# A change to a kernel

A Trainium2 kernel in raw Bass. Each change is traced through the code before it is run; then its result is given, and at the end why.

## The inputs

From the reference program:

~~~python
D_MODEL = 2048
BATCH = 1
SEQ = 256
DEPTH = 1
HEAD_DIM = 128
D_MIX = D_MODEL
GLA_HEADS = D_MIX // 2 // HEAD_DIM
GLA_DK = HEAD_DIM // 2
GLA_DV = HEAD_DIM
GLA_RANK = 16
GLA_TAU = 16.0
GLA_CHUNK = 64
FOX_HEADS = D_MIX // 4 // HEAD_DIM
FOX_BLOCK = 128
MEM_HEADS = 4
MEM_TOKENS = 256
N_OUT_HEADS = GLA_HEADS + FOX_HEADS + MEM_HEADS
D_FF = 4 * D_MODEL
EPS = 1e-6
N_MEM = 256
NSA_HEADS = 16
NSA_GROUPS = 4
NSA_HPG = NSA_HEADS // NSA_GROUPS
HEAD_DIM_2 = 64
NSA_WIDTH = NSA_HEADS * HEAD_DIM_2
KV_WIDTH = NSA_GROUPS * HEAD_DIM_2
CMP_LEN = 32
CMP_STRIDE = 16
CMP_HID = 2 * HEAD_DIM_2
SEL_BLK = 64
SEL_TOPN = 16
WIN = 512
Q_BLK = 128
FORCE_SCORE = 1e4
POOL_WINDOWS = (2, 4, 8, 16)
POOL_GROUPS = 4
POOL_WIDTH = D_MODEL // 2
POOL_GW = POOL_WIDTH // POOL_GROUPS
REL_BUCKETS = 32
REL_MAX_DIST = 2048
X_HEADS = 4
X_HEAD_DIM = 128
X_WIDTH = X_HEADS * X_HEAD_DIM
D_FF_2 = -(-8 * D_MODEL // (3 * 256)) * 256
_drawn_inputs = setup_inputs
def setup_inputs(seed=0):
    out = dict(first_inputs(seed))
    for name, value in second_inputs(seed + 1).items():
        if name != "x":
            out[name + "_2"] = value
    return out
def setup_inputs(seed=0):
    import zlib
    import numpy as np
    out = dict(_drawn_inputs(seed))
    spreads = {}
    factors = {'fox_q_norm_g': 8.0,
     'fox_k_norm_g': 8.0,
     'mem_norm_g': 6.809,
     'mem_q_norm_g': 8.0,
     'mem_k_norm_g': 8.0,
     'out_norm_g': 4.692,
     'mlp_norm_g': 2.924,
     'ln_ffn_post_2': 12.813,
     'cmp_pe_2': 16.68,
     'rel_bias_2': 7.553,
     'ln_mix_pre_2': 8.0,
     'ln_mix_post_2': 8.0,
     'ln_x_pre_2': 8.0,
     'ln_x_post_2': 8.0,
     'ln_mem_2': 8.0,
     'ln_ffn_pre_2': 3.119,
     'pool_scale_2': 8.0}
    for name, (base, spread) in spreads.items():
        noise = np.random.default_rng([zlib.crc32(name.encode()), seed]).standard_normal(out[name].shape)
        drawn = base * np.exp(spread * noise) if base else spread * noise
        out[name] = __import__('jax').numpy.asarray(drawn.astype(out[name].dtype))
    for name, factor in factors.items():
        out[name] = (out[name] * factor).astype(out[name].dtype)
    return out
~~~

## The kernel

This version passes the check below. Parts that the changes do not touch are left out, as marked.

~~~python
from contextlib import ExitStack
import numpy as np
import concourse.bass as bass
from concourse import mybir
F32 = mybir.dt.float32
F32R = mybir.dt.float32r
U32 = mybir.dt.uint32
BF16 = mybir.dt.bfloat16
ACT = mybir.ActivationFunctionType
ALU = mybir.AluOpType
AX = mybir.AxisListType.X
P = 128
S = 256
SB = S // P
D = 2048
KB = D // P
NT = 512
CK = 4
SLOTS = 4
EPS = 1e-6
# ... lines 21 to 49 left out
G_ATTN, G_MEM, G_MLP, G_MIX, G_X, G_MEM2, G_FFN, G_OUT = (16 * n for n in range(8))
B_GLA, G_FQ, G_FK, G_MQ, G_MK, G_POOL = 0, 4, 5, 6, 7, 8
def shape_constants():
    j, i = np.arange(P)[:, None], np.arange(P)[None, :]
    ident = (j == i).astype(np.float32)
# ... lines 55 to 77 left out
C_ID, C_BLK = 0, P
C_PART = C_BLK + 8
C_MASK = C_PART + 8
# ... lines 81 to 83 left out
def hybrid_blocks_kernel(nc, a, c_base, c_bands, out):
    es = ExitStack()
    with es:
# ... lines 87 to 96 left out
        def sem(name):
            return es.enter_context(nc.semaphore(name))
        raw = sb("raw", [P, SLOTS, CK, NT])
        whi = sb("whi", [P, 4, 2, NT], F32R)
        wlo = sb("wlo", [P, 4, 2, NT], F32R)
        xhi = sb("xhi", [P, KB, S], F32R)
        xlo = sb("xlo", [P, KB, S], F32R)
# ... lines 104 to 113 left out
        gain_t, gain2_t = gains[:, 0:P], gains[:, P:P + 16]
# ... lines 115 to 117 left out
        ybuf = sb("ybuf", [P, SB, D], at=proj_at)
# ... lines 119 to 123 left out
        post_gain = sb("post_gain", [P, D], at=proj_at + 16384)
# ... lines 125 to 204 left out
        junk2 = sb("junk2", [P, SB * NT], at=base_at + 4 * C_MASK)
# ... lines 206 to 208 left out
        ident = base[:, C_ID:C_ID + P]
        blkmask = base[:, C_BLK:C_BLK + 8]
        ps_a = es.enter_context(nc.psum_tensor("ps_a", [P, 4 * NT], F32))
        ps_b = es.enter_context(nc.psum_tensor("ps_b", [P, 4 * NT], F32))
        def bank(n):
            t = ps_a if n < 4 else ps_b
            return t[:, (n % 4) * NT:(n % 4 + 1) * NT]
        def walked(v):
            return v.rearrange("p (s n) -> p n s", s=2)
        def columns(n):
            return bank(n).rearrange("p (n s) -> p s n", s=2)
        def streams(v):
            return v.rearrange("p (s n) -> p s n", s=2)
        gates = proj2[:, :, NGL:NU]
        w_loaded = [sem(f"w_loaded{i}") for i in range(SLOTS)]
        cw1_loaded = [sem(f"cw1_loaded{i}") for i in range(2)]
        band_loaded, wpool_loaded = sem("band_loaded"), sem("wpool_loaded")
        hi_done, lo_done, pe_half, evicted = sem("hi_done"), sem("lo_done"), sem("pe_half"), sem("evicted")
        ld = {n: sem(f"ld_{n}") for n in ("ident", "gains", "base", "gw2", "bias", "cmp", "gain", "first", "second")}
        gain_sb, table_in = sem("gain_sb"), sem("table_in")
        feature_squared, feature_summed = sem("feature_squared"), sem("feature_summed")
        first_flat = sem("first_flat")
        flat_hi, flat_lo = sem("flat_hi"), sem("flat_lo")
        flat_loaded = [[sem(f"{n}_flat{j}") for j in range(4)] for n in ("mem", "x")] + [[sem("mem2_flat")] * 4]
        tail_sb, tail_ps = sem("tail_turning"), sem("tail_turned")
        n_sq, n_var, n_std, n_rstd = sem("norm_sq"), sem("norm_var"), sem("norm_std"), sem("norm_rstd")
        t_ps, t_y, t_hi, t_lo = sem("t_ps"), sem("t_y"), sem("t_hi"), sem("t_lo")
        dve_order, act_order = sem("dve_order"), sem("act_order")
        post_sq, post_var, post_std, post_done = sem("post_sq"), sem("post_var"), sem("post_std"), sem("post_done")
        a_tps, a_tsb = sem("att_tps"), sem("att_tsb")
        a_log, a_max, a_exp, a_pps, a_psb, a_o = (
            sem(n) for n in ("att_logits", "att_max", "att_exp", "att_pps", "att_psb", "att_o"))
        gla = {n: sem("gla_" + n) for n in ("turned", "gates", "logs", "d", "e", "q", "k", "zero",
                                            "tsb", "s", "att", "o", "sq", "rstd", "over", "mixed")}
        GAPS_TURNED, GATE_PRODUCT, QK_TURNED = 1, 2, 3
        GA_COPIED, FOX_Z, GLA_MIN, FOX_MIN, FOX_SUMS, GLA_SUMS = 1, 2, 3, 4, 5, 6
        hn = {n: sem("headnorm_" + n) for n in ("sq", "var", "std", "rstd", "rows")}
        hd = {n: sem("heads_" + n) for n in ("rows", "rowed", "logits", "max", "exp", "turned", "pt", "out", "copied", "sq", "rstd",
# ... lines 247 to 253 stand in the diff
        nb = {n: sem("branch_" + n) for n in ("logits", "max", "exp", "scaled", "pt", "pt_act", "pt_dve", "pv", "y", "hi", "lo")}
        merge_gate, y1_done = sem("merge_gate"), sem("y1_done")
        xa = {n: sem("xattn_" + n) for n in ("scaled", "values", "hi", "lo")}
        silu_done = sem("silu_done")
        stored = sem("stored")
        seg = {}
        at_c, at_q, at_t = 0, 0, 0
        q_after = []
        for name, tiles, chunks in (("memkv", 2, 4), ("in1", 1, 4), ("tail1", 1, 1), ("in1b", T1 - 1, 4), ("wout", 4, 4),
                                    ("mlp", 16, 8), ("in2", T2 - 1, 4), ("tail2", 1, 1), ("in2b", 1, 4), ("br", 8, 2),
                                    ("mixo", 4, 4), ("xk", 1, 4), ("xq", 1, 4), ("xv", 1, 4), ("xo", 4, 1), ("ffn", 11, 12)):
# ... lines 265 to 269 left out
            if name not in ("mlp", "ffn"):
# ... lines 271 to 288 left out
        def _(sp):
            def load(c, src, dst=None, i=None, chunks=0):
                more = 0 if i is None else i
                if c >= SLOTS:
                    sp.wait_ge(lo_done, q_after[c - SLOTS] + more * (2 * chunks))
# ... lines 294 to 297 left out
            def linear(name, first, last, kchunks=4):
                c0 = seg[name][0]
                for t in range(first, last):
                    for k in range(kchunks):
                        load(c0 + t * kchunks + k, rows(w1[name], k * CK * P, CK * P, t * NT))
# ... lines 303 to 353 left out
            sp.wait_ge(pe_half, seg["in2"][1] + 4)
# ... lines 355 to 393 left out
            for b in range(SB):
                for t in range(4):
                    sp.wait_ge(post_done, 16 + 4 * b + t + 1)
# ... lines 397 to 400 left out
        s_pp = small[:, 8:16]
        s_psq, s_pvar, s_pstd, s_prstd = (small[:, 88 + 2 * n:90 + 2 * n] for n in range(4))
# ... lines 403 to 432 left out
        norm_loaded = [None] + [sem(f"{n}_loaded") for n in ("x", "mem2")]
        QUADS = {}
        at = 0
        for name, kb in (("n3", 16), ("n4", 16), ("y1", 16), ("n5", 16), ("n6", 16)):
            QUADS[name] = (at, SB * kb // 4)
# ... lines 438 to 443 stand in the diff
            for j in range(groups):
                if j + 1 < groups:
                    group(j + 1)
                for k in range(2 * j, 2 * j + 2):
                    if k < halves:
# ... lines 449 to 452 left out
        def _(act):
            order = [0]
            def link(ins):
                order[0] += 1
                ins.then_inc(act_order, 1)
                act.wait_ge(act_order, order[0])
# ... lines 459 to 463 left out
            act.dma_start(base[:, 0:P], c_base[:, 0:P]).then_inc(ld["ident"], 16)
            def hi(q, i=None, halves=0, chunk=None, kn_=None):
                c = chunk
                more = 0 if i is None else i
                if q == 0:
                    act.wait_ge(ld["first"], 16)
                elif q == 2:
                    act.wait_ge(ld["second"], 16)
                else:
                    act.wait_ge(w_loaded[c % SLOTS], 16 * (loads_before(c) + 1) + more * (16 * halves // 8))
                if q >= 4:
                    act.wait_ge(pe_half, q - 3 + more * halves)
                j = q % 2
                if kn_ is None:
                    return copy(whi[:, q % 4], raw[:, c % SLOTS, 2 * j:2 * j + 2]).then_inc(hi_done, 1)
                n = kn_ * KB // 2
                return copy(whi[:, q % 4].rearrange("p k n -> p (k n)")[:, 0:n],
                            raw[:, c % SLOTS].rearrange("p k n -> p (k n)")[:, j * n:(j + 1) * n]).then_inc(hi_done, 1)
            def evict(t, q_end, dst, n, func=ACT.Copy):
                act.wait_ge(pe_half, q_end)
# ... lines 484 to 488 left out
            def post_squares(t, q_end):
                act.wait_ge(pe_half, q_end)
                if post_tile[0]:
                    act.wait_ge(post_sq, SB * post_tile[0])
                for b in range(SB):
                    nc.scalar.activation(junk2[:, b * NT:(b + 1) * NT], bank(2 * (t % 2) + b), ACT.Square,
                                               accum_out=s_pp[:, 4 * b + post_tile[0] % 4:4 * b + post_tile[0] % 4 + 1]
                                               ).then_inc(post_sq, 1)
                post_tile[0] += 1
# ... lines 498 to 500 left out
            def linear(name, first, last, out_of=None, kchunks=4, opened=0, behind={}, late=3):
                c0, q0, t0 = seg[name]
                n = 2 * kchunks
                pend = []
                for k in range(first * n, last * n):
                    if k >= opened:
                        hi(q0 + k, chunk=c0 + k // 2)
                    if k in behind:
                        behind[k]()
                    if out_of is not None:
                        if (k + 1) % n == 0:
                            pend.append((k + late, k // n))
                        if pend and pend[0][0] <= k:
                            _, t = pend.pop(0)
                            out_of(t, t0 + t, q0 + (t + 1) * n)
                def rest():
                    for _, t in pend:
                        out_of(t, t0 + t, q0 + (t + 1) * n)
                return rest
            def looped(name, pairs):
                c0, q0, _ = seg[name]
# ... lines 522 to 530 left out
            def square_sums(n):
# ... lines 532 to 537 left out
                else:
                    act.wait_ge(post_done, 8 * (n - 4))
# ... lines 540 to 547 left out
                nc.scalar.activation(s_std, s_var, ACT.Sqrt).then_inc(n_std, 1)
            def ahead_of(name):
                c0, q0, _ = seg[name]
                for k in range(2):
                    hi(q0 + k, chunk=c0)
            def hi_group(quads, j, x):
                t0 = QUADS[quads][0]
                for k in range(2 * j, 2 * j + 2):
                    b, kb = quad_dst(quads, k)
                    act.wait_ge(t_y, t0 + k + 1)
                    copy(x[:, kb:kb + 4, b * P:(b + 1) * P],
                         stage_t[:, (t0 + k) % 2].rearrange("p (k n) -> p k n", n=P)).then_inc(t_hi, 1)
            def enter(quads, name, free=None, halves=8, first=None, early=False, ahead_=3):
                c0, q0, _ = seg[name]
# ... lines 562 to 582 left out
            def q_end(name):
                names = list(seg)
                return seg[names[names.index(name) + 1]][1]
            def post_norm(n):
                act.wait_ge(post_var, n + 1)
                nc.scalar.activation(s_pstd, s_pvar, ACT.Sqrt).then_inc(post_std, 1)
            def load_post_gain(name):
                act.dma_start(post_gain[:], a[name][0:1, :].to_broadcast([P, D])).then_inc(ld["gain"], 16)
            def some(name, first, last):
                c0, q0, _ = seg[name]
                for k in range(first, last):
                    hi(q0 + k, chunk=c0 + k // 2)
            def flat_pair(n, j):
                src, g, x, _ = FLAT[n]
# ... lines 597 to 633 left out
            def exps(ps):
                for half_ in range(2):
                    act.wait_ge(a_max, half_ + 1)
                    for y in range(4 * half_, 4 * half_ + 4):
                        ins = nc.scalar.activation(pr[:, y], ps[:, y * S:(y + 1) * S], ACT.Exp, bias=s_neg[:, y:y + 1],
                                                   accum_out=s_sum[:, y:y + 1])
# ... lines 640 to 771 left out
            def out_hi(first):
                act.wait_ge(o_ps, first // 4 + 1)
                for kb in range(first, first + 4):
                    ins = nc.scalar.activation(ohi[:, kb], ps_b[:, (kb % 8) * S:(kb % 8 + 1) * S], ACT.Copy,
                                               scale=gain_t[:, G_OUT + kb:G_OUT + kb + 1])
# ... lines 777 to 799 left out
            c0, q0, _ = seg["mlp"]
# ... lines 801 to 815 left out
            def up_hi(g, i=None, base_=0, to=None, ps=None):
# ... lines 817 to 819 left out
                ps = ps_b[:, 1024:2048] if ps is None else ps
# ... lines 821 to 860 left out
            def sparse(n):
# ... lines 862 to 870 left out
                if n == 32:
                    act.wait_ge(ns["zero"], 1)
                    act.wait_ge(ns["hid"], 1)
                    for kv in range(2):
                        r = slice(kv * HD2, kv * HD2 + NSA_G * N_CMP)
                        nc.scalar.activation(hidt[r], bank(6)[r, 0:P], ACT.Gelu_apprx_tanh).then_inc(ns["gelu"], 1)
                if n == 46:
                    act.wait_ge(ns["t1"], 1)
                    for m in range(2):
                        nc.scalar.activation(nqt[:, 4 * m:4 * m + 4].rearrange("p x s -> p (x s)"), ps_b[:, m * 1024:(m + 1) * 1024],
                                             ACT.Copy, scale=HD2 ** -0.5).then_inc(ns["t1s"], 1)
# ... lines 882 to 908 left out
            def branch_split(g):
                act.wait_ge(pe_half, seg["in2b"][1] + g + 1)
# ... lines 911 to 916 left out
                copy(xhi[:, 2 * g:2 * g + 2], src).then_inc(nb["hi"], 1)
# ... lines 918 to 921 left out
            c0, q0, _ = seg["in2"]
# ... lines 923 to 933 left out
            c0, q0, _ = seg["br"]
# ... lines 935 to 938 left out
            act.wait_ge(pe_half, q_end("br") - 4)
# ... lines 940 to 943 left out
            act.wait_ge(pe_half, q_end("br"))
# ... lines 945 to 964 left out
            evict(seg["xk"][2], q_end("xk"), lambda b: xkv[:, b, 0:512], 4)
            act.wait_ge(post_done, 8)
# ... lines 967 to 971 left out
            evict(seg["xq"][2], q_end("xq"), lambda b: qx[:, b], 5)
# ... lines 973 to 976 left out
            ahead_of("xo")
            load_sqrt()
            probs(ps_b)
            act.wait_ge(pe_half, q_end("xv"))
            nc.scalar.activation(streams(xkv[:, 0, 512:1024]), columns(2 * (seg["xv"][2] % 2)), ACT.Copy, scale=s_rstd2[:, 0:1]
                                 ).then_inc(evicted, 1)
# ... lines 983 to 1001 stand in the diff
            c0, q0, _ = seg["ffn"]
            ng = D_FF2 // NT
            gbase, sbase = D_FF // NT, 2 * (D_FF // NT)
            def gate_rows(g, i=None):
                more = 0 if i is None else i
                q = q0 + 8 if g == 0 else q0 + 24 + 24 * (g - 1)
                act.wait_ge(pe_half, q + more * 24)
# ... lines 1009 to 1012 left out
                for b in range(SB):
                    nc.scalar.activation(streams(g_row[:, b]), columns(b), ACT.Silu, scale=s_rstd[:, b:b + 1]).then_inc(silu_done, 1)
            for k in range(8, 16):
                hi(q0 + k, chunk=c0 + k // 2)
                if k == 10:
                    gate_rows(0)
            for k in range(16, 32):
                hi(q0 + k, chunk=c0 + k // 2)
# ... lines 1021 to 1023 left out
            with act.Fori(0, ng - 2) as i:
                for k in range(24):
                    hi(q0 + 32 + k, i=i, halves=24, chunk=c0 + 16 + k // 2)
# ... lines 1027 to 1030 left out
            def last_hi(k):
                q, c = q0 + k0 + 8 + k, c0 + (k0 + 8 + k) // 2
                act.wait_ge(w_loaded[c % SLOTS], 16 * (loads_before(c) + 1))
                act.wait_ge(pe_half, q0 + k0 if k < 4 else q - 7)
                to = whi_last[:, k] if k < 4 else whi[:, q % 4]
                copy(to, raw[:, c % SLOTS, 2 * (k % 2):2 * (k % 2) + 2]).then_inc(hi_done, 1)
            for k in range(8):
                hi(q0 + k0 + k, chunk=c0 + (k0 + k) // 2)
            last_hi(0)
            up_hi(ng - 1, base_=gbase, to=uhi2, ps=ps_a[:, 0:1024])
            for k in range(1, 8):
                last_hi(k)
            load_sqrt()
# ... lines 1044 to 1055 stand in the diff
            def load_rows(n, rows_, src):
                for j in range(4):
                    c = slice(j * NT, (j + 1) * NT)
                    pool.dma_start(rows_[:, :, c], a[src][0].rearrange("(b p) d -> p b d", p=P)[:, :, c]).then_inc(norm_loaded[n], 16)
            def load_flat(n, src):
                for j in range(4):
                    c = slice(4 * j, 4 * j + 4)
# ... lines 1063 to 1067 left out
            pool.wait_ge(pe_half, 8)
            load_rows(1, h, "x")
            pool.wait_ge(pe_half, 16)
# ... lines 1071 to 1088 left out
            def distance(l):
# ... lines 1090 to 1095 left out
                G.tensor_tensor(ge[:, l % 2].rearrange("p x (m t) -> p (x m) t", t=2 * w), v,
                                v[:, :, w - 1:w].to_broadcast([P, 4 * S // (2 * w), 2 * w]), ALU.subtract).then_inc(gla["d"], 1)
# ... lines 1098 to 1126 left out
            pool.wait_ge(t_ps, sum(QUADS["y1"]))
# ... lines 1128 to 1131 left out
        def _(dve):
            order = [0]
            V = nc.vector
            def link(ins):
                order[0] += 1
                ins.then_inc(dve_order, 1)
                dve.wait_ge(dve_order, order[0])
            def lo(q, i=None, halves=0, chunk=None, kn_=None):
                more = 0 if i is None else i
                dve.wait_ge(hi_done, q + 1 + more * halves)
                j, c = q % 2, chunk
                if kn_ is None:
                    return V.tensor_tensor(wlo[:, q % 4], raw[:, c % SLOTS, 2 * j:2 * j + 2], whi[:, q % 4].bitcast(F32),
                                           ALU.subtract).then_inc(lo_done, 1)
                n = kn_ * KB // 2
                return V.tensor_tensor(wlo[:, q % 4].rearrange("p k n -> p (k n)")[:, 0:n],
                                       raw[:, c % SLOTS].rearrange("p k n -> p (k n)")[:, j * n:(j + 1) * n],
                                       whi[:, q % 4].rearrange("p k n -> p (k n)")[:, 0:n].bitcast(F32),
                                       ALU.subtract).then_inc(lo_done, 1)
            def q_end(name):
                names = list(seg)
                return seg[names[names.index(name) + 1]][1]
            def linear(name, first, last, evict=None, kchunks=4, opened=0, behind={}, late=3):
# ... lines 1155 to 1157 left out
                for k in range(first * n, last * n):
# ... lines 1159 to 1162 left out
                    if evict is not None:
                        if (k + 1) % n == 0:
                            pend.append((k + late, k // n))
                        if pend and pend[0][0] <= k:
                            _, t = pend.pop(0)
                            dve.wait_ge(pe_half, q0 + (t + 1) * n)
# ... lines 1169 to 1174 left out
            def looped(name, pairs, odd, proj):
# ... lines 1176 to 1194 left out
                last = 2 * pairs - 1
# ... lines 1196 to 1224 left out
            def ahead_of(name):
                c0, q0, _ = seg[name]
                for k in range(2):
                    lo(q0 + k, chunk=c0)
            def turned_rows(quads, j, gain):
                t0 = QUADS[quads][0]
                for k in range(2 * j, 2 * j + 2):
                    b, kb = quad_dst(quads, k)
                    dve.wait_ge(t_ps, t0 + k + 1)
                    if t0 + k >= 2:
                        dve.wait_ge(t_lo, t0 + k - 1)
                    ps = bank(4 + (t0 + k + 2) % 4)
                    if gain is None:
                        ins = V.tensor_copy(stage_t[:, (t0 + k) % 2], ps)
                    else:
                        ins = V.tensor_tensor(stage_t[:, (t0 + k) % 2].rearrange("p (k n) -> p k n", n=P),
                                              ps.rearrange("p (k n) -> p k n", n=P),
                                              gain[:, kb:kb + 4].unsqueeze(2).to_broadcast([P, 4, P]), ALU.mult)
                    ins.then_inc(t_y, 1)
            def lo_group(quads, j, x, low):
                t0 = QUADS[quads][0]
                for k in range(2 * j, 2 * j + 2):
                    b, kb = quad_dst(quads, k)
                    dve.wait_ge(t_hi, t0 + k + 1)
                    V.tensor_tensor(low[:, kb:kb + 4, b * P:(b + 1) * P],
                                    stage_t[:, (t0 + k) % 2].rearrange("p (k n) -> p k n", n=P),
                                    x[:, kb:kb + 4, b * P:(b + 1) * P].bitcast(F32), ALU.subtract).then_inc(t_lo, 1)
            def enter(quads, name, gain=None, halves=8, first=None, rows_of=None, late=False,
                      early=False, ahead_=3):
                c0, q0, _ = seg[name]
# ... lines 1255 to 1293 left out
            def post_rows(pairs):
                for t, b in pairs:
                    c = slice(t * NT, (t + 1) * NT)
                    V.scalar_tensor_tensor(h[:, b, c], ybuf[:, b, c], s_prstd[:, b:b + 1], h[:, b, c], ALU.mult,
                                           ALU.add).then_inc(post_done, 1)
            def post_group(j):
                post_rows([(j, b) for b in range(SB)])
            def post_norm(n):
                dve.wait_ge(post_sq, SB * 4 * (n + 1))
                link(V.reduce_sum(s_psq, s_pp.rearrange("p (b t) -> p b t", t=4), axis=AX))
                V.tensor_scalar(s_pvar, s_psq, 1.0 / D, EPS, ALU.mult, ALU.add).then_inc(post_var, 1)
                dve.wait_ge(post_std, n + 1)
                link(V.reciprocal(s_prstd, s_pstd))
# ... lines 1307 to 1311 left out
            def some(name, first, last):
                c0, q0, _ = seg[name]
                for k in range(first, last):
                    lo(q0 + k, chunk=c0 + k // 2)
# ... lines 1316 to 1696 left out
            def branch_maxima(x):
                for t in range(2):
                    dve.wait_ge(nb["logits"], 2 * x + t + 1)
                    for r in range(2):
                        for b in range(SB):
                            y = branch_row(x, t, r, b)
                            ins = V.tensor_tensor_reduce(branch_prob(t, r, b), branch_logits(t, r, b),
                                                         bias[:, 2 * x + t, (0 if b else P):S], 1.0, 3 * NEG, ALU.add, ALU.max,
                                                         accum_out=s_bmax[:, y:y + 1])
# ... lines 1706 to 1818 left out
            def branch_split(g):
                dve.wait_ge(nb["hi"], g + 1)
                src = att_o[:, 2 * g:2 * g + 2] if g < 4 else yt[g // 2 - 2][:, 2 * (g % 2):2 * (g % 2) + 2]
                V.tensor_tensor(xlo[:, 2 * g:2 * g + 2], src, xhi[:, 2 * g:2 * g + 2].bitcast(F32), ALU.subtract).then_inc(nb["lo"], 1)
            for n in range(8, LAST2):
                lo(q0 + n, chunk=c0 + n // 2)
                if n % 8 == 2:
                    dve.wait_ge(pe_half, q0 + n - 2)
# ... lines 1827 to 1833 left out
            dve.wait_ge(pe_half, qt_)
            in2_out(T2 - 2, tt - 1)
            for k in range(8):
                lo(qb + k, chunk=cb + k // 2)
                sparse(LAST2 + 2 + k)
                if k == 2:
                    dve.wait_ge(pe_half, qt_ + 2)
                    V.tensor_copy(stage_t[0:TAIL2, 0, 0:S], bank(2 * (tt % 2))[0:TAIL2, 0:S]).then_inc(tail_sb, 1)
# ... lines 1842 to 1849 left out
            c0, q0, _ = seg["br"]
            for k in range(4):
                lo(q0 + k, chunk=c0 + k // 2)
                if k == 2:
                    dve.wait_ge(pe_half, qb + 8)
# ... lines 1855 to 1875 left out
            dve.wait_ge(pe_half, q_end("br") - 4)
# ... lines 1877 to 1885 left out
            dve.wait_ge(pe_half, q_end("br"))
# ... lines 1887 to 1925 left out
            link(V.reciprocal(s_co, s_sum))
# ... lines 1927 to 1929 left out
            ahead_of("xo")
            turned_probs(ps_b)
            dve.wait_ge(pe_half, q_end("xv"))
            V.tensor_scalar(streams(xkv[:, 1, 512:1024]), columns(2 * (seg["xv"][2] % 2) + 1), s_rstd2[:, 1:2], None, ALU.mult
                            ).then_inc(xa["values"], 1)
            for k in range(2):
                dve.wait_ge(xa["hi"], k + 1)
# ... lines 1937 to 1958 stand in the diff
            ng = D_FF2 // NT
            def up_rows(g, i=None):
                more = 0 if i is None else i
                q = q0 + 16 if g == 0 else q0 + 32 + 24 * (g - 1)
                dve.wait_ge(pe_half, q + more * 24)
                dve.wait_ge(silu_done, sbase + 2 * g + 2 + more * 2)
                dve.wait_ge(u_tps, gbase + g + more)
                for b in range(SB):
                    ins = V.scalar_tensor_tensor(streams(u_row[:, b]), columns(2 + b), s_rstd[:, b:b + 1], streams(g_row[:, b]), ALU.mult, ALU.mult)
                ins.then_inc(u_row_done, 1)
            for k in range(8, 32):
                lo(q0 + k, chunk=c0 + k // 2)
# ... lines 1971 to 1974 left out
            for k in range(24):
                lo(q0 + 32 + k, chunk=c0 + 16 + k // 2)
                if k == 2:
                    up_rows(1)
                if k in (4, 6, 8, 10):
                    down_add(ybuf, k // 2 - 2, q0 + 32 + k - 2, first=True, banks=4)
                if k == 18:
                    up_lo(1, base_=gbase)
            with dve.Fori(1, ng - 2) as i:
                for k in range(24):
                    lo(q0 + 32 + k, i, 24, chunk=c0 + 16 + k // 2)
                    if k == 2:
                        up_rows(1, i)
                    if k in (4, 6, 8, 10):
                        t = k // 2 - 2
                        down_add(ybuf, t, q0 + 32 + k - 2, i, 24, n0=dbase + t - 3, banks=4)
                    if k == 18:
                        up_lo(1, i, gbase)
            k0 = 32 + 24 * (ng - 2)
            def last_lo(k):
                q, c = q0 + k0 + 8 + k, c0 + (k0 + 8 + k) // 2
                dve.wait_ge(hi_done, q + 1)
# ... lines 1997 to 2014 stand in the diff
                    V.scalar_tensor_tensor(h[:, b, c], gained[:, b, c], s_prstd[:, b:b + 1], h[:, b, c], ALU.mult,
                                           ALU.add).then_inc(post_done, 1)
            for k in range(16):
                if k < 8:
                    lo(q0 + k0 + k, chunk=c0 + (k0 + k) // 2)
                else:
# ... lines 2021 to 2023 left out
                if k in (4, 6, 8):
                    t = k // 2 - 2
                    down_add(ybuf, t, q0 + k0 + k - 2, n0=dbase + 4 * (ng - 2) + t - 3, banks=4)
                if k == 10:
                    down_add(ybuf, 3, q0 + k0 + 8, n0=dbase + 4 * (ng - 2), banks=4)
                if k == 8:
                    up_lo(ng - 1, base_=gbase, pair=(uhi2, ulo2), ps=ps_a[:, 0:1024])
# ... lines 2031 to 2047 left out
        def _(pe):
            mm = nc.tensor.matmul
            def half(q, banks, kbs, first, last, i=None, halves=0, xh=None, xl=None):
                xh, xl = (xhi, xlo) if xh is None else (xh, xl)
                more = 0 if i is None else i
                pe.wait_ge(lo_done, q + 1 + more * halves)
                w0, w1_ = whi[:, q % 4], wlo[:, q % 4]
                for j, kb in enumerate(kbs):
                    for b in range(SB):
                        o = bank(banks[b])
                        low = xl[kb // 8] if isinstance(xl, tuple) else xl
                        x0, x1 = xh[:, kb, b * P:(b + 1) * P], low[:, kb, b * P:(b + 1) * P]
                        m0, m1 = walked(w0[:, j]), walked(w1_[:, j])
                        mm(o, x0, m0, start=first and j == 0, stop=False)
                        mm(o, x0, m1, start=False, stop=False)
                        ins = mm(o, x1, m0, start=False, stop=last and j == len(kbs) - 1)
                ins.then_inc(pe_half, 1)
            def free(t, i=None, tiles=0):
                if t >= 2:
                    pe.wait_ge(evicted, t - 1 + (0 if i is None else i * tiles))
            def tile(name, t, kchunks=4, kb0=0, i=None, tiles=0, halves=0, ahead=None, behind={}, x=(None, None)):
                c0, q0, t0 = seg[name]
                g = t0 + t
                free(g, i, tiles)
                n = 2 * kchunks
                for k in range(n):
                    if k == n - 2 and ahead is not None:
                        ahead()
                    half(q0 + t * n + k, (2 * (g % 2), 2 * (g % 2) + 1), (kb0 + 2 * k, kb0 + 2 * k + 1), k == 0, k == n - 1,
                         i=i, halves=halves, xh=x[0], xl=x[1])
                    if k in behind:
                        behind[k]()
# ... lines 2080 to 2084 left out
            def tail(name, n, halves=range(2)):
# ... lines 2086 to 2089 left out
                for k in halves:
                    q = q0 + k
                    pe.wait_ge(lo_done, q + 1)
                    w0, w1_ = (w[:, q % 4].rearrange("p k n -> p (k n)")[:, 0:8 * n].rearrange("p (k n) -> p k n", n=n) for w in (whi, wlo))
                    for j in range(8):
                        x0, x1 = xhi[:, 8 * k + j], xlo[:, 8 * k + j]
# ... lines 2096 to 2098 left out
                    ins.then_inc(pe_half, 1)
# ... lines 2100 to 2105 left out
            def turn_group(quads, src, ready, j):
                t0 = QUADS[quads][0]
                ready(j)
                for k in range(2 * j, 2 * j + 2):
                    b, kb = quad_dst(quads, k)
                    if t0 + k >= 4:
                        pe.wait_ge(t_y, t0 + k - 3)
                    o = bank(4 + (t0 + k + 2) % 4)
                    for m in range(4):
                        ins = nc.tensor.transpose(o[:, m * P:(m + 1) * P], src[:, b, (kb + m) * P:(kb + m + 1) * P], ident)
                    ins.then_inc(t_ps, 1)
# ... lines 2117 to 2192 left out
            def head_weigh(m, src, v):
                pe.wait_ge(hd["pt"], 2 * m)
                for y in range(8):
                    last = 0 if m == 1 and y % 2 == 0 else 1
# ... lines 2197 to 2536 left out
            def split_done(j):
                pe.wait_ge(nb["lo"], j + 1)
# ... lines 2539 to 2574 left out
            def residual_rows(j):
                pe.wait_ge(post_done, 2 * (j + 1))
# ... lines 2577 to 2580 left out
            for k in range(8):
                if k % 2 == 0:
                    pe.wait_ge(t_lo, QUADS["n5"][0] + k + 2)
                half(q0 + k, (2 * (t0 % 2), 2 * (t0 % 2) + 1), (2 * k, 2 * k + 1), k == 0, k == 7)
# ... lines 2585 to 2592 left out
            pe.wait_ge(evicted, seg["xo"][2])
            pe.wait_ge(xa["values"], 1)
            for hh in range(4):
                for k in range(SB):
                    ins = mm(ps_b[:, hh * S:(hh + 1) * S], xkv[:, k, 512 + hh * HD:512 + (hh + 1) * HD], pt[:, 2 * hh:2 * hh + 2, k],
                             start=k == 0, stop=k == 1)
                if hh % 2:
                    ins.then_inc(a_o, 1)
            c0, q0, t0 = seg["xo"]
            free(t0)
# ... lines 2603 to 2623 stand in the diff
            ng = D_FF2 // NT
            up_tile(q0 + 8, banks=(2, 3))
            pe.wait_ge(silu_done, sbase + 2)
            up_tile(q0 + 16, between=None)
            pe.wait_ge(u_row_done, gbase + 1)
            u_transposes(0, base_=gbase)
# ... lines 2630 to 2649 left out
            for t in range(4):
                if t == 2:
                    u_transposes(ng - 1, base_=gbase, ps=ps_a[:, 0:1024])
# ... lines 2653 to 2655 left out
            for b in range(SB):
                if b:
                    pe.wait_ge(d_add, dbase + 4 * (ng - 1))
                for t in range(4):
                    o = bank((2, 3, 0, 1)[t] if b == 0 else 4 + t)
                    for k in range(2 * t, 2 * t + 2):
                        q = q0 + k0 + 8 + k
                        pe.wait_ge(lo_done, q + 1)
                        w0, w1_ = (whi_last[:, k], wlo_last[:, k]) if k < 4 else (whi[:, q % 4], wlo[:, q % 4])
                        for j in range(2):
                            kb = 2 * (k % 2) + j
                            x0, x1 = uhi2[:, kb, b * P:(b + 1) * P], ulo2[:, kb, b * P:(b + 1) * P]
                            m0, m1 = walked(w0[:, j]), walked(w1_[:, j])
# ... lines 2669 to 2675 stand in the diff
_GAINS = ["attn_norm_g", "mem_norm_g", "mlp_norm_g", "ln_mix_pre_2", "ln_x_pre_2", "ln_mem_2", "ln_ffn_pre_2", "out_norm_g",
          "gla_a_b", "fox_q_norm_g", "fox_k_norm_g", "mem_q_norm_g", "mem_k_norm_g", "pool_scale_2"]
def laid_out(inputs, index):
    flat = {n + "_t": np.asarray(inputs[n])[0].reshape(S, KB, P).transpose(2, 1, 0) for n in ("x", "mem", "mem_2")}
    flat["gains_t"] = np.concatenate([np.asarray(inputs[n]).reshape(-1, P) for n in _GAINS]).T
    table = np.concatenate([np.asarray(inputs["rel_bias_2"])[HEAD_ORDER], np.full((NSA_H, 1), NEG, np.float32)], 1)
# ... lines 2682 to 2713 left out
~~~

## The check

Each version is built for the chip and then run in the instruction-level simulator with its race detector on. The run must end, and the outputs must be finite and agree with the reference within bounds. A version can fail by a data race, a semaphore race, a deadlock, NaN or inf, wrong values, a read of memory that it has not written, or a refusal by the build. The simulator fills memory that was never written with NaN and refuses most reads of bytes that still belong to an earlier tile.

## Change 1, to the kernel above

~~~diff
--- before.py
+++ after.py
@@ -247,7 +247,7 @@
                                              "over", "mixed")}
         o_ps, o_hi, o_lo = sem("o_turned"), sem("o_hi"), sem("o_lo")
         u_row_done, u_tps, u_hi, u_lo, d_add = sem("u_row"), sem("u_tps"), sem("u_hi"), sem("u_lo"), sem("down_added")
-        last_half, last_add = sem("last_half"), sem("last_added")
+        row_tile, row_taken = sem("row_tile"), sem("row_taken")
         ns = {n: sem("nsa_" + n) for n in ("dup", "tk", "xpe", "zero", "t2", "t2s", "hid", "gelu", "hidt", "hidr", "kv", "kvs", "t1", "t1s",
                                            "log", "sub", "exp", "gate", "p", "pps", "psb", "oc", "cmp", "yps", "ysb", "pool",
                                            "pooled")}
@@ -438,6 +438,11 @@
             at += SB * kb // 4
         def quad_dst(name, k):
             return k % SB, 4 * (k // SB)
+        ROW_QUADS = ((0, 0), (0, 1), (1, 0), (1, 1), (0, 2), (1, 2), (0, 3), (1, 3))
+        def row_quad(k):
+            b, j = ROW_QUADS[k]
+            bank_ = bank(4 + (QUADS["n6"][0] + k + 2) % 4)
+            return [(4 * j + m, slice(b * P, (b + 1) * P), bank_[:, m * P:(m + 1) * P]) for m in range(4)]
         FLAT = ((mem_t, G_MEM, x2hi, x2lo), (x_t, G_ATTN, xhi, xlo), (mem2_t, G_MEM2, x2hi, x2lo))
         def opening(groups, halves, group, half_):
             group(0)
@@ -983,19 +988,46 @@
             for k in range(2):
                 act.wait_ge(a_o, 1 + k)
                 copy(xhi[:, 2 * k:2 * k + 2], bank(4 + k).rearrange("p (k n) -> p k n", n=S)).then_inc(xa["hi"], 1)
-            rest_xo = linear("xo", 0, 4, lambda t, tile, q: post_squares(tile, q), kchunks=1, opened=2, late=2)
-            c0, q0, _ = seg["ffn"]
-            for k in range(2):
-                hi(q0 + k, chunk=c0 + k // 2)
-            rest_xo()
-            post_norm(1)
-            for j in range(4):
-                if j == 0:
-                    act.wait_ge(pe_half, q_end("xo"))
-                hi_group("n6", j, xhi)
-                if j < 3:
-                    for k in range(2 * j + 2, 2 * j + 4):
-                        hi(q0 + k, chunk=c0 + k // 2)
+            some("xo", 2, 4)
+            _, qx_, tx = seg["xo"]
+            post_squares(tx, qx_ + 2)
+            some("xo", 4, 8)
+            post_squares(tx + 1, qx_ + 4)
+            def row_squares_of(b, t):
+                if b:
+                    act.wait_ge(pe_half, qx_ + 2 * t + 2)
+                else:
+                    act.wait_ge(row_tile, t - 1)
+                act.wait_ge(post_sq, 8 + 4 + 2 * b + t - 2)
+                nc.scalar.activation(junk2[:, b * NT:(b + 1) * NT], bank(2 * (t % 2) + b), ACT.Square,
+                                     accum_out=s_pp[:, 4 * b + t:4 * b + t + 1]).then_inc(post_sq, 1)
+            def row_root(b):
+                act.wait_ge(post_var, 2 + b)
+                nc.scalar.activation(s_pstd[:, b:b + 1], s_pvar[:, b:b + 1], ACT.Sqrt).then_inc(post_std, 1)
+            def row_hi(k):
+                act.wait_ge(t_ps, QUADS["n6"][0] + k + 1)
+                if k == 0:
+                    act.wait_ge(pe_half, qx_ + 4)
+                for kb, r, ps in row_quad(k):
+                    ins = nc.scalar.activation(xhi[:, kb, r], ps, ACT.Copy, scale=gain_t[:, G_FFN + kb:G_FFN + kb + 1])
+                ins.then_inc(t_hi, 1)
+            row_squares_of(0, 2)
+            row_squares_of(0, 3)
+            row_root(0)
+            some("ffn", 0, 1)
+            row_hi(0)
+            some("ffn", 1, 2)
+            row_hi(1)
+            row_squares_of(1, 2)
+            some("ffn", 2, 3)
+            row_squares_of(1, 3)
+            row_root(1)
+            some("ffn", 3, 4)
+            row_hi(2)
+            row_hi(3)
+            for k in range(4, 8):
+                some("ffn", k, k + 1)
+                row_hi(k)
             square_sums(6)
             act.wait_ge(post_done, 16)
             load_post_gain("ln_ffn_post_2")
@@ -1044,12 +1076,12 @@
             for b in range(SB):
                 for t in range(4):
                     n = 4 * b + t
-                    act.wait_ge(last_add, n + 1)
+                    act.wait_ge(row_taken, 1 + n + 1)
                     if n > 1:
                         act.wait_ge(post_sq, 16 + n - 1)
                     nc.scalar.activation(junk2[:, (n % 2) * NT:(n % 2 + 1) * NT], ybuf[:, b, t * NT:(t + 1) * NT], ACT.Square,
                                          accum_out=s_pp[:, n:n + 1]).then_inc(post_sq, 1)
-                act.wait_ge(post_var, 3 + b)
+                act.wait_ge(post_var, 4 + b)
                 nc.scalar.activation(s_pstd[:, b:b + 1], s_pvar[:, b:b + 1], ACT.Sqrt).then_inc(post_std, 1)
         @block.gpsimd
         def _(pool):
@@ -1937,22 +1969,58 @@
                 V.tensor_tensor(xlo[:, 2 * k:2 * k + 2], bank(4 + k).rearrange("p (k n) -> p k n", n=S),
                                 xhi[:, 2 * k:2 * k + 2].bitcast(F32), ALU.subtract).then_inc(xa["lo"], 1)
             xo_gained = post_gained(1)
-            linear("xo", 0, 4, lambda t, tile: xo_gained(t, tile) if t < 3 else None, kchunks=1, opened=2, late=2)
-            c0, q0, t0 = seg["ffn"]
-            ffn_gain = gain_t[:, G_FFN:G_FFN + 16]
-            for k in range(2):
-                lo(q0 + k, chunk=c0 + k // 2)
-            post_norm(1)
-            post_group(0)
-            for j in range(4):
-                turned_rows("n6", j, ffn_gain)
-                if j == 1:
-                    xo_gained(3, t0 - 1)
-                lo_group("n6", j, xhi, xlo)
-                if j < 3:
-                    post_group(j + 1)
-                    for k in range(2 * j + 2, 2 * j + 4):
-                        lo(q0 + k, chunk=c0 + k // 2)
+            _, qx_, tx = seg["xo"]
+            def row_gained(b, t):
+                dve.wait_ge(post_sq, 8 + 4 + 2 * b + t - 1)
+                return V.tensor_tensor(streams(ybuf[:, b, t * NT:(t + 1) * NT]), columns(2 * (t % 2) + b),
+                                       streams(post_gain[:, t * NT:(t + 1) * NT]), ALU.mult)
+            def row_norm(b):
+                dve.wait_ge(post_sq, 8 + 4 + 2 * b + 2)
+                link(V.reduce_sum(s_psq[:, b:b + 1], s_pp[:, 4 * b:4 * b + 4], axis=AX))
+                V.tensor_scalar(s_pvar[:, b:b + 1], s_psq[:, b:b + 1], 1.0 / D, EPS, ALU.mult, ALU.add).then_inc(post_var, 1)
+            def row_norm_end(b):
+                dve.wait_ge(post_std, 2 + b)
+                link(V.reciprocal(s_prstd[:, b:b + 1], s_pstd[:, b:b + 1]))
+            def row_residual(k):
+                b, t = ROW_QUADS[k]
+                post_rows([(t, b)])
+            def row_lo(k):
+                dve.wait_ge(t_hi, QUADS["n6"][0] + k + 1)
+                for kb, r, ps in row_quad(k):
+                    ins = V.scalar_tensor_tensor(xlo[:, kb, r], ps, gain_t[:, G_FFN + kb:G_FFN + kb + 1], xhi[:, kb, r].bitcast(F32),
+                                                 ALU.mult, ALU.subtract)
+                ins.then_inc(t_lo, 1)
+            some("xo", 2, 4)
+            dve.wait_ge(pe_half, qx_ + 2)
+            xo_gained(0, tx)
+            some("xo", 4, 8)
+            dve.wait_ge(pe_half, qx_ + 4)
+            xo_gained(1, tx + 1)
+            row_gained(0, 2).then_inc(row_taken, 1)
+            row_norm(0)
+            row_norm_end(0)
+            row_residual(0)
+            row_residual(1)
+            some("ffn", 0, 1)
+            row_lo(0)
+            some("ffn", 1, 2)
+            row_lo(1)
+            link(row_gained(0, 3))
+            some("ffn", 2, 3)
+            row_norm(1)
+            row_norm_end(1)
+            row_residual(2)
+            some("ffn", 3, 4)
+            row_gained(1, 2).then_inc(evicted, 1)
+            row_lo(2)
+            row_residual(3)
+            row_lo(3)
+            row_gained(1, 3).then_inc(evicted, 1)
+            dve.wait_ge(evicted, tx + 4)
+            for k in range(4, 8):
+                row_residual(k)
+                some("ffn", k, k + 1)
+                row_lo(k)
             row_scale(6)
             c0, q0, _ = seg["ffn"]
             gbase, sbase, dbase = D_FF // NT, 2 * (D_FF // NT), 4 * (D_FF // NT)
@@ -1997,18 +2065,18 @@
                 to, x = (wlo_last[:, k], whi_last[:, k]) if k < 4 else (wlo[:, q % 4], whi[:, q % 4])
                 V.tensor_tensor(to, raw[:, c % SLOTS, 2 * (k % 2):2 * (k % 2) + 2], x.bitcast(F32), ALU.subtract).then_inc(lo_done, 1)
             def last_sum(b, t):
-                dve.wait_ge(last_half, 4 * b + t + 1)
+                dve.wait_ge(row_tile, 2 + 4 * b + t + 1)
                 d = streams(ybuf[:, b, t * NT:(t + 1) * NT])
-                V.tensor_tensor(d, d, columns((2, 3, 0, 1)[t] if b == 0 else 4 + t), ALU.add).then_inc(last_add, 1)
+                V.tensor_tensor(d, d, columns((2, 3, 0, 1)[t] if b == 0 else 4 + t), ALU.add).then_inc(row_taken, 1)
             def last_gain(b, t):
-                dve.wait_ge(last_add, 4 * b + t + 1)
+                dve.wait_ge(row_taken, 1 + 4 * b + t + 1)
                 c = slice(t * NT, (t + 1) * NT)
                 return V.tensor_tensor(gained[:, b, c], ybuf[:, b, c], post_gain[:, c], ALU.mult)
             def last_rows(b):
                 dve.wait_ge(post_sq, 16 + 4 * b + 4)
                 link(V.reduce_sum(s_psq[:, b:b + 1], s_pp[:, 4 * b:4 * b + 4], axis=AX))
                 V.tensor_scalar(s_pvar[:, b:b + 1], s_psq[:, b:b + 1], 1.0 / D, EPS, ALU.mult, ALU.add).then_inc(post_var, 1)
-                dve.wait_ge(post_std, 3 + b)
+                dve.wait_ge(post_std, 4 + b)
                 link(V.reciprocal(s_prstd[:, b:b + 1], s_pstd[:, b:b + 1]))
                 for t in range(4):
                     c = slice(t * NT, (t + 1) * NT)
@@ -2603,21 +2671,62 @@
             for k in range(2):
                 pe.wait_ge(xa["lo"], k + 1)
                 half(q0 + k, (2 * (t0 % 2), 2 * (t0 % 2) + 1), (2 * k, 2 * k + 1), k == 0, k == 1)
-            for t in range(1, 4):
-                tile("xo", t, 1)
-            def residual_added(j):
-                pe.wait_ge(post_done, 8 + 2 * (j + 1))
-            assert seg["xo"][2] % 2 == 0
+            tile("xo", 1, 1)
+            def half_rows(q, b, o, k, first, last):
+                pe.wait_ge(lo_done, q + 1)
+                w0, w1_ = whi[:, q % 4], wlo[:, q % 4]
+                for j, kb in enumerate((2 * k, 2 * k + 1)):
+                    x0, x1 = xhi[:, kb, b * P:(b + 1) * P], xlo[:, kb, b * P:(b + 1) * P]
+                    m0, m1 = walked(w0[:, j]), walked(w1_[:, j])
+                    mm(o, x0, m0, start=first and j == 0, stop=False)
+                    mm(o, x0, m1, start=False, stop=False)
+                    ins = mm(o, x1, m0, start=False, stop=last and j == 1)
+                if b:
+                    ins.then_inc(pe_half, 1)
+                return ins
+            def row_turn(k):
+                n = QUADS["n6"][0] + k
+                b, j = ROW_QUADS[k]
+                pe.wait_ge(post_done, 8 + k + 1)
+                if k < 4:
+                    pe.wait_ge(t_y, n - 3)
+                else:
+                    pe.wait_ge(t_lo, n - 3)
+                for kb, _, ps in row_quad(k):
+                    ins = nc.tensor.transpose(ps, h[:, b, kb * P:(kb + 1) * P], ident)
+                ins.then_inc(t_ps, 1)
+            assert t0 % 2 == 0
+            free(t0 + 2)
+            for t in (2, 3):
+                if t == 3:
+                    free(t0 + 3)
+                for k in range(2):
+                    ins = half_rows(q0 + 2 * t + k, 0, bank(2 * (t % 2)), k, k == 0, k == 1)
+                ins.then_inc(row_tile, 1)
+            for t in (2, 3):
+                for k in range(2):
+                    half_rows(q0 + 2 * t + k, 1, bank(2 * (t % 2) + 1), k, k == 0, k == 1)
+                    if (t, k) in ((2, 1), (3, 0)):
+                        row_turn(t + k - 3)
+            def split_rows(k):
+                pe.wait_ge(t_lo, QUADS["n6"][0] + k + 1)
             c0, q0, tile0 = seg["ffn"]
-            turn_group("n6", h, residual_added, 0)
-            for k in range(8):
-                if k == 0:
+            pe.wait_ge(row_taken, 1)
+            for b in range(SB):
+                if b:
                     pe.wait_ge(evicted, tile0 - 1)
+                for k in range(4):
+                    if k % 2 == 0:
+                        split_rows(2 * b + k // 2)
+                    half_rows(q0 + k, b, bank(b), k, k == 0, False)
+                    if k % 2:
+                        row_turn(2 + 2 * b + k // 2)
+            for k in range(4, 8):
                 if k % 2 == 0:
-                    pe.wait_ge(t_lo, QUADS["n6"][0] + k + 2)
-                half(q0 + k, (0, 1), (2 * k, 2 * k + 1), k == 0, k == 7)
-                if k in (0, 2, 4):
-                    turn_group("n6", h, residual_added, k // 2 + 1)
+                    split_rows(k + 1)
+                half(q0 + k, (0, 1), (2 * k, 2 * k + 1), False, k == 7)
+                if k < 6:
+                    row_turn(k + 2)
             pe.wait_ge(evicted, tile0)
             c0, q0, _ = seg["ffn"]
             gbase, sbase, dbase = D_FF // NT, 2 * (D_FF // NT), 4 * (D_FF // NT)
@@ -2669,7 +2778,7 @@
                             mm(o, x0, m0, start=kb == 0, stop=False)
                             mm(o, x0, m1, start=False, stop=False)
                             ins = mm(o, x1, m0, start=False, stop=kb == 3)
-                    ins.then_inc(last_half, 1)
+                    ins.then_inc(row_tile, 1)
 _INS = ["x", "mem", "w_in", "gla_a_w2", "fox_f_b", "w_mem_kv", "w_out", "w_up", "w_down", "mem_2", "ln_mix_post_2", "ln_x_post_2",
         "ln_ffn_post_2", "w_in_2", "cmp_w1_2", "w_pool_2", "w_br_attn_2", "w_br_pool_2", "w_mix_out_2",
         "w_xq_2", "w_xkv_2", "w_xo_2", "w_gate_2", "w_up_2", "w_down_2"]
~~~

### Trace

1. The diff, hunk by hunk.
   - Semaphores: `last_half`/`last_add` become `row_tile`/`row_taken`.
   - Shared: `ROW_QUADS` and `row_quad(k)` are added, mapping quad k to a row block b, a column block j and a bank among 4..7.
   - ACT, xo and ffn opening: per-row squares into `junk2`/`s_pp`, per-row `Sqrt`, and `row_hi` reading the turned PSUM bank straight into `xhi`. `post_sq`, `post_std` and `t_hi` are touched.
   - ACT, end: waits move to `row_taken, 1 + n + 1` and `post_var, 4 + b`.
   - DVE, xo and ffn opening: `row_gained`, `row_norm`, `row_residual`, `row_lo`, with `row_taken`, `evicted`, `post_var`, `post_done`, `t_lo`.
   - DVE, end: offsets 2, 1 and 4 on `row_tile`, `row_taken`, `post_std`.
   - PE, xo and ffn opening: `half_rows`, `row_turn`, split loops over b, with `row_tile`, `pe_half`, `t_ps`.
   - PE, end: `last_half` becomes `row_tile`.

2. Bank map. `QUADS` grows by SB * 16 // 4 = 8 per name, so n6 starts at 32. `bank(4 + (32 + k + 2) % 4)` gives bank 6 for k=0, 7 for k=1, 4 for k=2, 5 for k=3, 6 for k=4, and so on. The xo tiles use banks 0..3 (t=2: 0 and 1, t=3: 2 and 3), so they do not overlap the turned quads.

3. `post_sq` counts. It stands at 8 after the first post norm, and two `post_squares` bring 12. `row_squares_of(0,2)` waits 8+4+0+2-2 = 12 and makes 13. (0,3) waits 13 and makes 14; (1,2) waits 14 and makes 15; (1,3) waits 15 and makes 16. `row_gained` waits 13, 14, 15, 16 in the matching order, so ACT has left each bank before DVE reads it. `row_norm(b)` waits 14 and 16. The final waits from 16 up still fit.

4. `post_var` and `post_std`: 1 from norm 0, then 2 and 3 from the rows. `row_root(b)` waits `2 + b` and `row_norm_end(b)` waits `2 + b`. The tail therefore needs 4 and 5, which `4 + b` states on both engines. `row_tile` has 2 increments in xo, so the tail's `2 + 4 * b + t + 1` is right; `row_taken` has 1, matching `1 + n + 1`.

5. Do the DVE residuals read `ybuf` before it lands? `row_gained(0,2)` precedes the `link` calls in `row_norm(0)`; `row_gained(0,3)` is itself linked; `row_gained(1,2)` and (1,3) raise `evicted`, and `dve.wait_ge(evicted, tx + 4)` precedes residuals 4..7. The count fits: tiles up to tx-1 give tx, `xo_gained` of tiles 0 and 1 gives tx+2, and these two give tx+4. Closed by those waits.

6. `xhi` reuse. `row_hi(0)` writes `xhi` kb 0..3 for b=0, which xo tiles 2 and 3 also read. The first quad turn on PE follows both b=0 loops, and `row_hi` waits `t_ps`; the Trainium skill (TensorE) states that matmuls start and complete in program order. Quads 0 and 1 touch only b=0 columns, and quad 2 is turned after every xo half. No overlap.

7. Which quads does PE turn? The lines are:
   `if (t, k) in ((2, 1), (3, 0)): row_turn(t + k - 3)`.
   Trip t=2, k=0: no call. Trip t=2, k=1: 2+1-3 = 0, so `row_turn(0)`. Trip t=3, k=0: 3+0-3 = 0, so `row_turn(0)` again. Trip t=3, k=1: no call. Then the ffn loop, `row_turn(2 + 2 * b + k // 2)` at k=1 and 3, gives 2, 3 for b=0 and 4, 5 for b=1; `row_turn(k + 2)` at k=4, 5 gives 6, 7. The calls are 0, 0, 2, 3, 4, 5, 6, 7, and quad 1 is never turned.

8. Does the second `row_turn(0)` wait for readers of bank 6? Its waits are `post_done, 9` and `t_y, 29`, both already met by the first call. In between stands `half_rows(q0 + 6, 1, bank(3), ...)`, which waits `lo_done` for xo half 6. `some("xo", 4, 8)` satisfies that before either engine reaches `row_hi(0)` or `row_lo(0)`. No `t_hi` or `t_lo` wait stands before the second turn.

9. Meanwhile ACT runs `row_hi(0)` after `t_ps` reaches 33, which the first turn supplies, and reads the four 128-column pieces of bank 6. DVE's `row_lo(0)` reads the same bank after `t_hi`. PE's second set of transposes writes those same columns. The first `t_ps` orders only the first write before the reads; nothing orders the reads before the second write. The Trainium skill (PSUM) says a TensorE write and a ScalarE or VectorE access to one bank and quadrant at the same time is an unarbitrated collision. The bytes rewritten are equal in value, but the accesses remain unordered.

10. What follows for quad 1? `row_hi(1)` waits `t_ps, 34`, met by the second `row_turn(0)`, and then reads bank 7, which still holds older PSUM contents. Columns 512..1023 of row block 0 would enter the ffn wrongly. That is a value error as well, visible only at the output. The bank was used by earlier turned quads (n5 among them), so its bytes are not unwritten.

11. Does a hang come earlier? `t_ps` still gets 8 increments, so its waits are met. `row_turn(2)` needs `post_done` 11, hence residual 2, hence `post_sq` 16, which needs `pe_half` at qx+8; PE has passed that. `split_rows(0)` and (1) need `t_lo` 33 and 34, which DVE gives after `row_hi`. `hi` of ffn half 0 needs `pe_half` qx+5, given by the b=1 half of tile 2. ffn half 3 needs qx+8, also given. No cycle is found.

12. New operands: `row_hi` and `row_lo` each have one PSUM tensor input and write SBUF, and the gain is a [P, 1] pointer scalar. The transposes use fp32 `h` and `ident`, as `turn_group` did. Legal.

13. Weighing: the counts of the norm chain and the tail close. The repeated index 0 puts an unguarded PE write into bank 6 against ACT and DVE reads, unordered on every schedule and met before any output exists. The missing quad 1 would give wrong values later. The forecast is that the race detector stops the run on bank 6, with wrong values as the second possibility.

Verdict before the run: it fails with a data race (chance of passing: 3 in 100).

### Result

The version failed with a data race.

~~~text
PsumBankConflict: PSUM bank conflict (core 0): Activation READ(ps_b) and the earlier PE WRITE(ps_b) both use PSUM bank 6, partitions 0-31, and nothing orders them: the earlier instruction is PE instruction #8399 and engine Activation is only synchronized with PE instructions through #8389.
Prior Instruction I-12597 :  PE Matmult out=[dt.float32@ps_b_set+1408:[[2048, 128], [1, 128]]] in=[dt.float32@base_59_set:[[2448, 128], [1, 128]], dt.float32@h_54_set+384:[[4096, 128], [1, 128]]] start_tensor_calc=True stop_tensor_calc=True is_transpose=True tile_size=(128, 128) tile_position=(0, 0)  update:S[t_ps]++1
Current Instruction I-2775 : ACT Activation wait:S[pe_half]>=616 out=[dt.float32r@xhi_52_set:[[4096, 128], [1, 128]]] in=[dt.float32@ps_b_set+1024:[[2048, 128], [1, 128]], 0, dt.float32@gains_61_set+96:[[144, 128], [1, 1]], 0] func=ActivationFunctionType.Copy 
~~~

## Why change 1 failed

Another version passed the same check. Against the failing version:

~~~diff
--- before.py
+++ after.py
@@ -2707,7 +2707,7 @@
                 for k in range(2):
                     half_rows(q0 + 2 * t + k, 1, bank(2 * (t % 2) + 1), k, k == 0, k == 1)
                     if (t, k) in ((2, 1), (3, 0)):
-                        row_turn(t + k - 3)
+                        row_turn(t - 2)
             def split_rows(k):
                 pe.wait_ge(t_lo, QUADS["n6"][0] + k + 1)
             c0, q0, tile0 = seg["ffn"]
~~~

`if (t, k) in ((2, 1), (3, 0)): row_turn(t + k - 3)` gives 2+1-3 = 0 and 3+0-3 = 0, so PE turns quad 0 twice and quad 1 at no point.

`row_quad(0)` lies in bank 6. `row_hi(0)` waits for `t_ps` 32+0+1 = 33, which the first turn supplies. Between the two turns' last transposes come six matmuls of `half_rows` and four transposes: 8389 + 6 + 4 = 8399. That fits the message exactly: Activation is synchronized through #8389, and #8399 is the second turn's last transpose (column 1408 = 1024 + 3*128, `h` column 384). The second turn's waits, `post_done` 9 and `t_y` 29, were already met by the first turn, so ACT's read at column 1024 is unordered with it.

The repair, `row_turn(t - 2)`, gives 0 and 1. The second turn then goes to bank 7, and `row_hi(1)`'s wait for `t_ps` 34 orders its read. That is a cure.

The deciding rule, one bank shared by two engines with no order, is in the message and in the Trainium skill's PSUM page. A chip is harmed too: the page gives error 1004 and wrong reads for a collision that happens in time, and by the code quad 1 is stale on any schedule (not run).

The trace in hindsight. Step 7 decided it, by running the four trips, which give 0 and 0, and then the ffn loops, which give 2 to 7. Steps 8 and 9 then named the bank, the two engines and the missing order that the message reports. Step 5's count of `evicted` rests on the left-out body of `post_gained`. Step 11 found no cycle; the repaired version's pass agrees with that: the one-line repair leaves the increments of `t_ps` as they are and only raises the second turn's waits, to `post_done` 10 and `t_y` 30, so the failing version waits for no more than the version that passed. The second fault named in step 10, quad 1 left unturned, is real by the code, though no run shows it, and the passing version does not have it, since `t - 2` gives 1 at t = 3.

To carry over. Where a change calls a routine with an index computed from loop variables under a list of trips, evaluate the index for each listed trip and check that every quad is produced once; a repeated index also rewrites a bank whose readers were released by the first count.
